# A change to a kernel

A Trainium2 kernel in raw Bass. Each change is traced through the code before it is run; then its result is given, and at the end why.

## The inputs

From the reference program:

~~~python
D_MODEL = 1024
BATCH = 1
SEQ = 512
DEPTH = 2
GRID_W = 64
CTX_LEN = 256
N_MIXERS = 2
N_RET_LAYERS = (DEPTH + 1) // 2
N_CONV_LAYERS = DEPTH // 2
RET_HEADS = 4
RET_QK_DIM = D_MODEL // RET_HEADS
RET_V_DIM = 2 * RET_QK_DIM
RET_QK_TOTAL = RET_HEADS * RET_QK_DIM
RET_V_TOTAL = RET_HEADS * RET_V_DIM
RET_IN_DIM = 2 * RET_QK_TOTAL + 2 * RET_V_TOTAL
RET_CHUNK = 128
ROPE_AXES = (64, 96, 96)
ROPE_THETA = 10000.0
CONV_WIDTH = 31
N_EXPERTS = 64
TOP_K = 8
N_GROUPS = 8
TOPK_GROUPS = 4
EXPERT_DIM = 256
SHARED_DIM = 256
ROUTE_SCALE = 2.5
MOE_BLOCK = 128
NORM_EPS = 1e-6
LN_EPS = 1e-5
kernel_name = 'hybrid_retention_conformer_moe_dit'
_drawn_inputs = setup_inputs
def setup_inputs(seed: int = 0) -> dict:
    key = jax.random.key(seed)
    ks = jax.random.split(key, 32)
    def nrm(k, shape, scale):
        return jax.random.normal(k, shape, jnp.float32) * scale
    D = D_MODEL
    p = 1.0 - 2.0 ** (-5.0 - np.arange(RET_HEADS))
    decay_base = jnp.asarray(np.log(p / (1.0 - p)), jnp.float32)
    return {
        'x': nrm(ks[0], (BATCH, SEQ, D), 1.0),
        'c': nrm(ks[1], (BATCH, D), 1.0),
        'ctx': nrm(ks[2], (BATCH, CTX_LEN, D), 1.0),
        'c_ctx': nrm(ks[3], (D,), 1.0),
        'mod_w': nrm(ks[4], (DEPTH, D, 6 * D), 0.5 * D ** -0.5),
        'mod_b': nrm(ks[5], (DEPTH, 6 * D), 0.02),
        'norms': 1.0 + nrm(ks[6], (DEPTH, 4, D), 0.05),
        'ret_w_in': nrm(ks[7], (N_RET_LAYERS, D, RET_IN_DIM), D ** -0.5),
        'ret_w_out': nrm(ks[8], (N_RET_LAYERS, RET_V_TOTAL, D), RET_V_TOTAL ** -0.5),
        'ret_decay': decay_base[None, None, :] + nrm(ks[9], (N_RET_LAYERS, 2, RET_HEADS), 0.1),
        'conv_w1': nrm(ks[10], (N_CONV_LAYERS, D, 2 * D), D ** -0.5),
        'conv_b1': nrm(ks[11], (N_CONV_LAYERS, 2 * D), 0.02),
        'conv_dw': nrm(ks[12], (N_CONV_LAYERS, CONV_WIDTH, D), CONV_WIDTH ** -0.5),
        'conv_b_dw': nrm(ks[13], (N_CONV_LAYERS, D), 0.02),
        'conv_ln_g': 1.0 + nrm(ks[14], (N_CONV_LAYERS, D), 0.05),
        'conv_ln_b': nrm(ks[15], (N_CONV_LAYERS, D), 0.02),
        'conv_w2': nrm(ks[16], (N_CONV_LAYERS, D, D), D ** -0.5),
        'conv_b2': nrm(ks[17], (N_CONV_LAYERS, D), 0.02),
        'moe_router': nrm(ks[18], (DEPTH, D, N_EXPERTS), D ** -0.5),
        'moe_bias': nrm(ks[19], (DEPTH, N_EXPERTS), 0.01),
        'moe_w1': nrm(ks[20], (DEPTH, N_EXPERTS, D, EXPERT_DIM), D ** -0.5),
        'moe_w3': nrm(ks[21], (DEPTH, N_EXPERTS, D, EXPERT_DIM), D ** -0.5),
        'moe_w2': nrm(ks[22], (DEPTH, N_EXPERTS, EXPERT_DIM, D), EXPERT_DIM ** -0.5),
        'shared_w1': nrm(ks[23], (DEPTH, D, SHARED_DIM), D ** -0.5),
        'shared_w3': nrm(ks[24], (DEPTH, D, SHARED_DIM), D ** -0.5),
        'shared_w2': nrm(ks[25], (DEPTH, SHARED_DIM, D), SHARED_DIM ** -0.5),
    }
def setup_inputs(seed=0):
    import zlib
    import numpy as np
    out = dict(_drawn_inputs(seed))
    spreads = {}
    factors = {'conv_b1': 3.302, 'conv_ln_b': 3.652, 'conv_b2': 2.819}
    for name, (base, spread) in spreads.items():
        noise = np.random.default_rng([zlib.crc32(name.encode()), seed]).standard_normal(out[name].shape)
        drawn = base * np.exp(spread * noise) if base else spread * noise
        out[name] = __import__('jax').numpy.asarray(drawn.astype(out[name].dtype))
    for name, factor in factors.items():
        out[name] = (out[name] * factor).astype(out[name].dtype)
    return out
~~~

## The kernel

This version passes the check below. Parts that the changes do not touch are left out, as marked.

~~~python
from contextlib import ExitStack
import numpy as np
import concourse.bass as bass
from concourse import mybir
ALU = mybir.AluOpType
ACT = mybir.ActivationFunctionType
AX = mybir.AxisListType
F32 = mybir.dt.float32
I32 = mybir.dt.int32
ds = bass.ds
P = 128
D = 1024
KT = D // P
SEQ = 512
# ... lines 15 to 20 left out
W = 512
MODW = 6 * D
# ... lines 23 to 28 left out
F = 256
# ... lines 30 to 37 left out
C_ID = 0
# ... lines 39 to 48 left out
C_DUMP = C_EPS + 2
C_ONEPLUS = C_DUMP + 1
C_ALL = C_ONEPLUS + 4
MOD_PARTS = [(0, 0, 3, 1, (None, 0, 1)), (0, 3, 3, 1, (None, 2, 3)), (1, 0, 2, 1, (None, 0)), (1, 2, 4, 2, (1, None, 2, 3))]
DB = D // P
def shape_constants():
# ... lines 55 to 62 left out
    at = np.arange(SEQ)
# ... lines 64 to 78 left out
    for part, (_, _, _, scale, _) in enumerate(MOD_PARTS):
        c[:, C_ONEPLUS + part] = r // DB == scale
    return c
class Steps:
    def __init__(self, eng, sem):
        self.eng, self.sem, self.n = eng, sem, 0
# ... lines 85 to 88 left out
    def then(self, ins):
        self.eng.wait_ge(self.sem, self.done(ins))
def peeled(eng, n):
    yield 0
    with eng.Fori(1, n) as i:
        yield i
def after(eng, sem, n):
    if not isinstance(n, int) or n > 0:
        eng.wait_ge(sem, n)
def build(nc, x, c, ctx, c_ctx, mod_w, mod_b, norms, ret_w_in, ret_w_out, ret_decay,
# ... lines 99 to 101 left out
    with ExitStack() as stack:
        def sem(name):
# ... lines 104 to 109 stand in the diff
        cst = sb("cst", C_ALL)
        h = sb("h", NT * D)[:, :].rearrange("p (j d) -> p j d", j=NT)
        modb = sb("modb", MODW)[:, :].rearrange("p (r d) -> p r d", r=6)
        uT = sb("uT", KT * SEQ)[:, :].rearrange("p (t n) -> p t n", t=KT)
        ring_all = sb("ring", 4 * KT * W)
        ring = [ring_all[:, s * KT * W:(s + 1) * KT * W] for s in range(4)]
# ... lines 116 to 118 left out
        ps = stack.enter_context(nc.psum_tensor("ps", [P, 8, W], F32))
        ident = cst[:, C_ID:C_ID + P]
        ones = cst[:, C_ONE:C_ONE + P]
        cos = cst[:, C_COS:C_COS + SEQ + CTX]
        sin = cst[:, C_SIN:C_SIN + SEQ + CTX]
        eps_norm = cst[:, C_EPS:C_EPS + 1]
        eps_ln = cst[:, C_EPS + 1:C_EPS + 2]
# ... lines 126 to 133 left out
        c_act = col[:, 112:128].rearrange("p (t r) -> p t r", r=2)
        def view(off, n):
            assert off + n <= arena_cols
            return arena[:, off:off + n]
# ... lines 138 to 151 left out
        otmp = modb[:, 0:2, :].rearrange("p r d -> p (r d)")[:, BAND:BAND + SEQ]
# ... lines 153 to 165 stand in the diff
        chp = view(9472, 8 * 36).rearrange("p (c k) -> p c k", c=KT)
# ... lines 167 to 188 left out
        at = 14336
# ... lines 190 to 195 left out
        bias = small(64)
# ... lines 197 to 232 left out
        s_cact = sem("c_silu")
# ... lines 234 to 240 stand in the diff
        s_nrms, s_nu, s_ntp, s_ncp = (sem(n) for n in ("norm_rms", "norm_u", "norm_turned", "norm_uT"))
        class Norm:
            def __init__(self, stage, tile):
                self.stage, self.tile = stage, tile
# ... lines 245 to 258 left out
        s_cag, s_csg, s_zin = sem("conv_glu_product"), sem("conv_gate"), sem("conv_glu")
# ... lines 260 to 264 left out
        class MoeFixed:
            def __init__(self, t):
                self.wr, self.bias = sem(t + "router_in"), sem(t + "bias_in")
                self.urow = [sem(t + f"u_stored{s}") for s in range(2)]
                self.logit, self.score = sem(t + "logits"), sem(t + "scores")
                self.sel, self.cnt, self.nblk = sem(t + "selected"), sem(t + "counts"), sem(t + "blocks")
                self.pos, self.started, self.blk = sem(t + "slots"), sem(t + "started"), sem(t + "block_experts")
                self.ctrl = sem(t + "control")
                self.zero, self.zeroed = sem(t + "zero"), sem(t + "spare_rows_zeroed")
                self.oh, self.list, self.tok = sem(t + "one_hots"), sem(t + "lists"), sem(t + "token_index")
                self.init = sem(t + "sums_started")
                self.sums = [sem(t + f"sums_in{j}") for j in range(NT)]
                self.sw = sem(t + "shared_in")
                self.sup, self.ssg, self.sh = sem(t + "shared_up"), sem(t + "shared_silu"), sem(t + "shared_h")
                self.sy, self.sacc = sem(t + "shared_y"), sem(t + "shared_sum")
                self.tail = sem(t + "blocks_done")
        class MoeLoop:
            def __init__(self, t):
                self.w1 = [sem(t + f"w1_in{s}") for s in range(2)]
                self.w3 = [sem(t + f"w3_in{s}") for s in range(2)]
                self.w2 = [sem(t + f"w2_in{s}") for s in range(2)]
                self.idx = sem(t + "index")
                self.xg = [sem(t + f"x_gathered{s}") for s in range(2)]
                self.xt = sem(t + "x_turned")
                self.xc = sem(t + "xT")
                self.g1 = sem(t + "gate_product")
                self.up = sem(t + "up_product")
                self.sg = sem(t + "gate_silu")
                self.hm = sem(t + "expert_h")
                self.ht = sem(t + "expert_h_turned")
                self.hc = sem(t + "expert_hT")
                self.y = sem(t + "expert_y")
                self.yc = sem(t + "expert_y_copied")
                self.yo = sem(t + "expert_y_added")
        mf = MoeFixed("moe_")
        mo = [MoeLoop(f"moe{i}_") for i in range(2)]
        s_out = sem("out_stored")
        win = ret_w_in[0].rearrange("(p t) n -> p t n", t=KT)
        wqk = ring[0].rearrange("p (t n) -> p t n", t=KT)
        wv = ring[1].rearrange("p (t n) -> p t n", t=KT)
        wg = ring[2].rearrange("p (t n) -> p t n", t=KT)
        wo = [r.rearrange("p (c n) -> p c n", c=4) for r in ring]
        wo_dram = ret_w_out[0].rearrange("(h c p) n -> h p c n", h=HEADS, p=P)
        panel = [r.rearrange("p (t n) -> p t n", t=KT) for r in ring]
        half_panel = [ring[3][:, s * KT * F:(s + 1) * KT * F].rearrange("p (t n) -> p t n", t=KT) for s in range(2)]
        def load_mod_rows(q, part):
            layer, first, _, _, norm_of = MOD_PARTS[part]
            b = mod_part[part]
            cols = slice(first * D, (first + len(norm_of)) * D)
            q.dma_start(b.bias, mod_b[layer, cols].rearrange("(b n) -> b n", n=P)).then_inc(s_mbias[part % 2], 16)
            for row, w in enumerate(norm_of):
# ... lines 316 to 323 stand in the diff
        def _(sp):
            sp.dma_start(c_raw[:, 0, :], c[0].rearrange("(p t) -> p t", t=KT)).then_inc(s_c, 16)
            sp.dma_start(c_raw[:, 1, :], c_ctx.rearrange("(p t) -> p t", t=KT)).then_inc(s_c, 16)
            def mod_panel(n):
                if n >= 3:
                    sp.wait_ge(s_mps, n - 2)
                sp.dma_start(panel[n % 3], mod_w_p[0][:, :, n * W:(n + 1) * W]).then_inc(s_mw[n % 3], 16)
            for n in range(3):
                mod_panel(n)
            sp.dma_start(cst[:, :], consts).then_inc(s_const, 16)
            for part in range(2):
                load_mod_rows(sp, part)
# ... lines 336 to 342 left out
            sp.wait_ge(s_mout, 32)
            sp.dma_start(cmod.rearrange("p r d -> p (r d)"), mod_rows[0, 1, 0:2 * D].partition_broadcast(P)).then_inc(s_cmod, 16)
            sp.dma_start(modb[:, 0:3, :].rearrange("p r d -> p (r d)"), mod_rows[0, 0, 0:3 * D].partition_broadcast(P)).then_inc(s_modm, 16)
            for n in range(9, 12):
                mod_panel(n)
            sp.wait_ge(s_mps, 12)
            for hd in peeled(sp, HEADS):
                after(sp, s_kc, hd)
                sp.dma_start(wqk[:, :, 0:DK], win[:, :, ds(hd * DK, DK)]).then_inc(s_wqk, 16)
                sp.dma_start(wqk[:, :, DK:2 * DK], win[:, :, ds(hd * DK + D, DK)]).then_inc(s_wqk, 16)
                after(sp, s_v, hd * KEYT)
                sp.dma_start(wv, win[:, :, ds(hd * DV + 2 * D, DV)]).then_inc(s_wv, 16)
                after(sp, s_g, hd * 4)
                sp.dma_start(wg, win[:, :, ds(hd * DV + 4 * D, DV)]).then_inc(s_wg, 16)
            sp.wait_ge(s_mout, 48)
            sp.dma_start(modb[:, 3:6, :].rearrange("p r d -> p (r d)"), mod_rows[0, 0, 3 * D:6 * D].partition_broadcast(P)).then_inc(s_modf, 16)
# ... lines 359 to 366 left out
            def moe(i, mixer, mixer_y):
# ... lines 368 to 370 left out
                sp.dma_start(bias, moe_bias[i].partition_broadcast(P)).then_inc(mf.bias, 16)
# ... lines 372 to 386 left out
                def load(s, b):
                    e = sp.value_load(ctrl[0:1, ds(b, 1)] if not isinstance(b, int) else ctrl[0:1, b:b + 1], min_val=0, max_val=NE - 1)
                    w1, w3, w2 = expert(s)
                    sp.dma_start(w1, moe_w1[i].rearrange("e (p t) f -> p e (t f)", t=KT)[:, ds(e, 1), :].rearrange("p e (t f) -> p (e t) f", t=KT)).then_inc(m.w1[s], 16)
                    sp.dma_start(w3, moe_w3[i].rearrange("e (p t) f -> p e (t f)", t=KT)[:, ds(e, 1), :].rearrange("p e (t f) -> p (e t) f", t=KT)).then_inc(m.w3[s], 16)
                    return w2, e
                def load2(s, w2, e):
                    sp.dma_start(w2, moe_w2[i].rearrange("e (p f) d -> p e (f d)", f=FT)[:, ds(e, 1), :].rearrange("p e (f d) -> p (e f) d", f=FT)).then_inc(m.w2[s], 16)
# ... lines 395 to 398 left out
                if i == 0:
                    sp.wait_ge(s_mout, 64)
# ... lines 401 to 416 left out
            for s in (0, 2, 1, 3):
                sp.dma_start(panel[s], cw1[:, :, s * W:(s + 1) * W]).then_inc(s_cw1[s], 16)
# ... lines 419 to 425 left out
            for s in range(2):
                sp.dma_start(panel[2 * s], cw2[:, :, s * W:(s + 1) * W]).then_inc(s_cw2[s], 16)
            load_mod_rows(sp, 3)
            sp.wait_ge(s_cag, KT)
            for n in range(8):
                if n >= 2:
                    sp.wait_ge(s_mps, 20 + n - 1)
                sp.dma_start(panel[1 + 2 * (n % 2)], mod_w_p[1][:, :, 2 * D + n * W:2 * D + (n + 1) * W]).then_inc(s_mw[n % 2], 16)
            sp.wait_ge(s_mout, 80)
            sp.dma_start(modb[:, 2:6, :].rearrange("p r d -> p (r d)"), mod_rows[1, 0, 2 * D:6 * D].partition_broadcast(P)).then_inc(s_modf, 16)
# ... lines 436 to 438 left out
                sp.dma_start(out[0, j * P:(j + 1) * P, :], h[:, j, :]).then_inc(s_out, 16)
# ... lines 440 to 445 stand in the diff
                    pool.wait_ge(s_mps, 12 + n - 1)
                pool.dma_start(half_panel[n % 2], mod_w_p[1][:, :, n * F:(n + 1) * F]).then_inc(s_mwh[n % 2], 16)
            def moe(i, mixer):
                m = mo[i]
# ... lines 450 to 455 stand in the diff
                pool.wait_ge(mf.ctrl, i + 1)
                pairs = pool.value_load(ctrl[0:1, BLOCKS:BLOCKS + 1], min_val=1, max_val=PAIRS)
                def column(at, table, b, n):
                    colb = table[:, b:b + 1] if isinstance(b, int) else table[:, ds(b, 1)]
                    pool.tensor_copy(idx_col[:, at:at + 1], colb).then_inc(m.idx, 1)
# ... lines 461 to 485 left out
                pool.wait_ge(m.yo, pairs * 32)
# ... lines 487 to 492 stand in the diff
            st = Steps(act, s_act)
            def rms(ns, tiles, src, junk, ready):
# ... lines 495 to 497 left out
                act.activation(sd[:, 0:tiles], ss[:, 0:tiles], ACT.Sqrt, bias=eps_norm, scale=1.0 / D).then_inc(ns, 1)
            def to_uT(ns, tiles, dst):
                for j in range(tiles):
                    act.wait_ge(s_ntp, ns.tile + j + 1)
                    act.activation(dst[:, :, j * P:(j + 1) * P],
                                   ps[:, 2 * (j % 2):2 * (j % 2) + 2, :].rearrange("p b (t n) -> p (b t) n", n=P), ACT.Copy)\
# ... lines 504 to 516 stand in the diff
            act.wait_ge(s_const, 16)
            act.wait_ge(s_ctx, 16)
            rms(s_nrms, 2, lambda j: ctx_x[:, j, :], junk, lambda j: None)
            to_uT(n_ctx, 2, uTc)
# ... lines 521 to 527 stand in the diff
                act.activation(band, band, ACT.Exp).then_inc(s_bexp, 1)
                after(act, s_o, hd * 4)
                for m in range(KEYT):
                    after(act, s_v, hd * KEYT + (m + 1))
                    act.activation(V[:, m, :], ps[:, 5 + m % 3, :], ACT.Copy).then_inc(s_vc, 1)
# ... lines 533 to 540 left out
                act.activation(orstd, ps[:, 3, :], ACT.Sqrt, bias=eps_norm, scale=1.0 / DV).then_inc(s_ord, 1)
# ... lines 542 to 545 left out
            def moe(i, mixer):
                m = mo[i]
# ... lines 548 to 553 stand in the diff
                    act.wait_ge(mf.sup, i * 2 * FT + f + 1)
                    act.activation(sgs[:, f, :], ps[:, f, :], ACT.Silu).then_inc(mf.ssg, 1)
                for j in range(NT):
                    act.wait_ge(mf.sy, i * 2 * NT + 2 * j + 2)
# ... lines 558 to 564 stand in the diff
                for it in peeled(act, pairs):
                    for s in range(2):
                        after(act, m.g1, it * 2 + (s + 1))
                        act.activation(ex_g[:, s, :], ps[:, 0, 0:F], ACT.Silu).then_inc(m.sg, 1)
                        after(act, m.ht, it * 2 + (s + 1))
                        act.activation(ex_hT[:, s], ps[:, 4, 0:F].rearrange("p (f n) -> p f n", f=FT), ACT.Copy).then_inc(m.hc, 1)
                        after(act, m.y, it * 2 + (s + 1))
                        after(act, m.yo, it * 32 + (s - 1) * 16 if not isinstance(it, int) else 0)
                        act.activation(yb[:, s, :], ps[:, 5:7, :].rearrange("p b n -> p (b n)"), ACT.Copy,
                                       scale=wslot[:, ds(it * 2 + s, 1)] if not isinstance(it, int) else wslot[:, s:s + 1]).then_inc(m.yc, 1)
# ... lines 575 to 578 left out
            to_uT(n_mix[1], NT, uT)
            act.wait_ge(s_ccolp, 1)
            act.activation(chp, ps[:, 4, 0:KT * 36].rearrange("p (c k) -> p c k", c=KT), ACT.Copy).then_inc(s_ccol, 1)
            act.wait_ge(s_ccol, 1)
            for cc in range(KT):
                act.wait_ge(s_cag, cc + 1)
# ... lines 585 to 591 stand in the diff
                act.wait_ge(s_lcen, cc + 1)
# ... lines 593 to 596 left out
            act.activation(lrs, ps[:, 5, :], ACT.Sqrt, bias=eps_ln, scale=1.0 / D).then_inc(s_lsd, 1)
            for cc in range(KT):
                act.wait_ge(s_lnx, cc + 1)
                act.activation(zin[:, cc, 0:SEQ], cacc[:, cc, :], ACT.Silu, bias=chp[:, cc, 33:34], scale=chp[:, cc, 32:33])\
# ... lines 601 to 605 left out
        def _(pe):
            def turn(ns, tiles, src, first):
                for j in range(tiles):
# ... lines 609 to 611 left out
                    for t in range(KT):
# ... lines 613 to 646 stand in the diff
                for e in range(2):
                    for t in range(KT):
                        last = pe.matmul(ps[:, e, :], wqk[:, t, 0:DK].rearrange("p (m e) -> p e m", e=2)[:, e, :], uT[:, t, :],
# ... lines 650 to 652 left out
                for e in range(2):
                    for t in range(KT):
                        last = pe.matmul(ps[:, 2 + e, :], wqk[:, t, DK:2 * DK].rearrange("p (m e) -> p e m", e=2)[:, e, :], uT[:, t, :],
# ... lines 656 to 700 left out
            for j in range(NT):
                for half in range(2):
                    for cc in range(4 * HEADS):
                        pe.wait_ge(s_wo[cc // 4], 16)
                        last = pe.matmul(ps[:, 2 * j + half, :], yT[:, cc, j * P:(j + 1) * P], wo[cc // 4][:, cc % 4, half * W:(half + 1) * W],
                                         start=(cc == 0), stop=(cc == 4 * HEADS - 1))
                last.then_inc(s_y, 1)
            def moe(i, mixer):
# ... lines 709 to 721 stand in the diff
                                         start=(t == 0), stop=(t == KT - 1))
# ... lines 723 to 725 left out
                for wi, w in enumerate((w1, w3)):
                    for f in range(FT):
                        for t in range(KT):
                            last = pe.matmul(ps[:, 2 * wi + f, :], w[:, t, :].rearrange("p (m f) -> p f m", f=FT)[:, f, :], uT[:, t, :],
# ... lines 730 to 735 stand in the diff
                pe.wait_ge(mf.nblk, i * 2 + 2)
                for j in range(NT):
                    pe.matmul(ps[:, 5, j * NE:(j + 1) * NE], nblk_b[0:NE, :], cst[0:NE, C_TRI:C_TRI + NE], start=True, stop=False)
                    for jj in range(j):
                        pe.matmul(ps[:, 5, j * NE:(j + 1) * NE], ones, sel[:, jj, :], start=False, stop=False)
                    last = pe.matmul(ps[:, 5, j * NE:(j + 1) * NE], cst[:, C_TRI:C_TRI + P], sel[:, j, :], start=False, stop=True)
                last.then_inc(mf.pos, 1)
                pe.matmul(ps[0:NE, 6, 0:1], cst[0:NE, C_TRII:C_TRII + NE], cnt[0:NE, 4:5], start=True, stop=True).then_inc(mf.started, 1)
# ... lines 744 to 747 left out
                for j in range(NT):
                    if j >= 2:
                        pe.wait_ge(mf.sacc, i * NT + j - 1)
                    for half in range(2):
                        for f in range(FT):
# ... lines 753 to 760 stand in the diff
                        last = pe.matmul(ps[:, 7, 0:2 * BLOCKS], oh_r[:, j % 2, k, :], oh_b[:, j % 2, k].rearrange("p w b -> p (w b)"),
# ... lines 762 to 766 left out
                def turn_x(s, n, part):
                    if part == 0:
                        after(pe, m.xg[s], n)
                    for t in range(4 * part, 4 * part + 4):
                        last = pe.transpose(ps[:, 2 + t // 4, (t % 4) * P:(t % 4 + 1) * P],
                                            xg[:, s, :].rearrange("n (p t) -> n t p", t=KT)[:, t, :], ident)
                    if part == 1:
# ... lines 774 to 776 left out
                for it in peeled(pe, pairs):
                    for s in range(2):
# ... lines 779 to 798 left out
                        for half in range(2):
                            for f in range(FT):
                                last = pe.matmul(ps[:, 5 + half, :], ex_hT[:, s, f, :], w2[:, f, half * W:(half + 1) * W],
# ... lines 802 to 807 left out
            for cc in range(KT):
                last = pe.transpose(ps[:, 4, cc * 36:(cc + 1) * 36], chrow[0:36, cc * P:(cc + 1) * P], ident[0:36, 0:36])
            last.then_inc(s_ccolp, 1)
            for cc in range(KT):
                if cc >= 2:
                    pe.wait_ge(s_zin, cc - 1)
                for gate in range(2):
                    s = 2 * gate + cc // 4
                    pe.wait_ge(s_cw1[s], 16)
                    for t in range(KT):
# ... lines 818 to 826 stand in the diff
                last = pe.matmul(ps[:, 4, :], ones, cacc[:, cc, :], start=(cc == 0), stop=(cc == KT - 1))
# ... lines 828 to 834 left out
            for j in range(NT):
                if j >= 2:
                    pe.wait_ge(s_y, NT + j - 1)
                for half in range(2):
                    for cc in range(KT):
                        last = pe.matmul(ps[:, 2 * (j % 2) + half, :], zin[:, cc, j * P:(j + 1) * P], panel[2 * half][:, cc, :],
# ... lines 841 to 843 left out
        @block.vector
# ... lines 845 to 862 stand in the diff
                st.then(dve.reciprocal(rs[:, 0:tiles], sd[:, 0:tiles]))
                for j in range(tiles):
# ... lines 865 to 867 left out
                    dve.tensor_tensor(dst(j), dst(j), shift, ADD).then_inc(s_nu, 1)
            def residual(key, src, gate, tmp):
                dve.wait_ge(s_yrms, h_base[key] // (2 * NT) + 1)
                st.then(dve.reciprocal(rs[:, 0:NT], sd[:, 0:NT]))
                for j in range(NT):
                    if j >= 1:
                        dve.wait_ge(s_h, h_base[key] + 2 * j)
# ... lines 875 to 881 stand in the diff
            dve.wait_ge(s_log, 2)
            z, d2, r2, sv, s2, q = dec_t[1], dec_t[2], dec_t[3], dec_t[4], dec_t[5], dec_t[0]
            st.then(dve.tensor_scalar(d2, z, 2.0, None, ADD))
# ... lines 885 to 888 left out
            for k in (13, 11, 9, 7, 5, 3):
                st.then(dve.scalar_tensor_tensor(q, q, 1.0 / k, s2, ADD, MUL))
            st.then(dve.scalar_tensor_tensor(q, q, 1.0, sv, ADD, MUL))
            st.then(dve.tensor_scalar(d2, dec, 0.0, None, MIN))
            st.then(dve.scalar_tensor_tensor(r2, q, -2.0, d2, MUL, ADD))
            st.then(dve.tensor_copy(lgf, r2[:, 0:4]))
            st.then(dve.tensor_scalar(nlgb, r2[:, 4:8], -1.0, None, MUL))
# ... lines 896 to 901 stand in the diff
            norm_modulate(n_mix[0], NT, lambda j: h[:, j, :], modb[:, 1, :], modb[:, 0, :], lambda j: ubuf[:, j % 2, :],
                          lambda j: dve.wait_ge(s_ntp, n_mix[0].tile + j - 1))
# ... lines 904 to 910 stand in the diff
            for hd in peeled(dve, HEADS):
                st.n = hd * per_head + base
                after(dve, s_sc, hd * KEYT)
                st.then(dve.tensor_scalar(band, pos, 0.0, lgf[:, ds(hd, 1)], MAX, MUL))
                bt = rot.rearrange("p i n -> p (i n)")[:, 0:BAND]
                after(dve, s_o, hd * 4)
                st.then(dve.tensor_scalar(bt, pos, 0.0, nlgb[:, ds(hd, 1)], MIN, MUL))
                dve.tensor_tensor(band, band, bt, ADD).then_inc(s_band, 1)
                after(dve, s_bexp, hd + 1)
                st.then(dve.tensor_tensor(band[:, 640:640 + P], band[:, 640:640 + P], ident, ADD))
                for m in range(2):
                    last = dve.tensor_tensor(dctx[:, m, :], band[:, 640 - P * (m - 2):640 - P * (m - 2) + SEQ],
                                             band[:, 640 - P * (m + 4):640 - P * (m + 4) + SEQ], ADD)
# ... lines 924 to 926 left out
                for signal, a, b, cs, dst in (
                    (s_q, ps[:, 0, :], ps[:, 1, :], slice(0, SEQ), qT),
                    (s_k, ps[:, 2, :], ps[:, 3, :], slice(0, SEQ), kT[:, :, 0:SEQ]),
                    (s_kc, ps[:, 4, 0:CTX], ps[:, 4, CTX:2 * CTX], slice(SEQ, SEQ + CTX), kT[:, :, SEQ:SEQ + CTX]),
                ):
# ... lines 932 to 941 left out
                    dve.tensor_tensor(dst[:, 1, :], rot[:, 2, 0:n], rot[:, 3, 0:n], ADD).then_inc(s_qkr, 1)
# ... lines 943 to 951 left out
                for cc in range(4):
# ... lines 953 to 956 left out
                    dve.tensor_tensor(yT[:, ds(hd * 4 + cc, 1), :].rearrange("p o n -> p (o n)"), otmp, sgT[:, cc, :], MUL).then_inc(s_yT, 1)
            st.n = base + HEADS * per_head
            residual("ret", lambda j: ps[:, 2 * j:2 * j + 2, :].rearrange("p b n -> p (b n)"), modb[:, 2, :], junk)
            def moe(i, mixer):
# ... lines 961 to 963 left out
                def free(j):
                    dve.wait_ge(s_ntp, n_moe[i].tile + j - 1)
# ... lines 966 to 972 stand in the diff
                dve.wait_ge(mf.bias, i * 16 + 16)
                st.then(dve.tensor_tensor(biased, score, bias.unsqueeze(1).to_broadcast([P, NT, NE]), ADD))
# ... lines 975 to 978 left out
                st.then(dve.tensor_tensor(gsx[:, :, 0:NG], gtop[:, :, :, 0], gtop[:, :, :, 1], ADD))
# ... lines 980 to 988 left out
                for j in range(NT):
                    st.done(dve.tensor_tensor(rep[:, j].rearrange("p (g k) -> p g k", g=NG), biased[:, j].rearrange("p (g k) -> p g k", g=NG),
                                              gmask[:, j].unsqueeze(2).to_broadcast([P, NG, PER]), MUL))
# ... lines 992 to 1008 left out
                dve.tensor_reduce(cnt[0:NE, 4:5], cnt[0:NE, 0:4], AX.X, ADD).then_inc(mf.nblk, 1)
# ... lines 1010 to 1013 left out
                dve.tensor_scalar(started[0:NE, 0:BLOCKS], cst[0:NE, C_IOTA:C_IOTA + BLOCKS], cnt[0:NE, 6:7], None, ALU.is_ge).then_inc(mf.started, 1)
# ... lines 1015 to 1025 left out
                dve.tensor_scalar(ctrl[0:1, BLOCKS:BLOCKS + 1], ps[0:1, 6, 256:257], 0.5, 0.25, MUL, ADD).then_inc(mf.ctrl, 1)
# ... lines 1027 to 1047 left out
                for j in range(NT):
# ... lines 1049 to 1056 left out
                    dve.tensor_scalar(oh, oh, cst[:, C_TOK + j:C_TOK + j + 1], None, MUL).then_inc(mf.oh, 1)
# ... lines 1058 to 1062 left out
                dve.tensor_scalar(tok_idx, ps[:, 7, 0:BLOCKS], -1.0, 0.0, ADD, MAX).then_inc(mf.tok, 1)
# ... lines 1064 to 1069 left out
                for it in peeled(dve, pairs):
                    for s in range(2):
                        after(dve, m.sg, it * 2 + (s + 1))
                        after(dve, m.up, it * 2 + (s + 1))
                        dve.tensor_tensor(ex_h[:, s, :], ps[:, 1, 0:F], ex_g[:, s, :], MUL).then_inc(m.hm, 1)
# ... lines 1075 to 1084 left out
            for cc in range(KT):
                dve.wait_ge(s_csg, cc + 1)
                dve.scalar_tensor_tensor(zin[:, cc, HALO:HALO + SEQ], ps[:, 2 * (cc % 2), :], chp[:, cc, 34:35], sgate[:, cc % 2, :], ADD, MUL)\
                    .then_inc(s_zin, 1)
            dve.wait_ge(s_zin, KT)
# ... lines 1090 to 1092 left out
            for pr in peeled(dve, KT // 2):
                st.n = pr * per + base
                for k in range(TAPS):
                    for u in range(2):
                        z_ = zin[:, ds(pr * 2 + u, 1), k:k + SEQ].rearrange("p o n -> p (o n)")
                        a_ = cacc[:, ds(pr * 2 + u, 1), :].rearrange("p o n -> p (o n)")
                        w_ = chp[:, ds(pr * 2 + u, 1), k:k + 1].rearrange("p o n -> p (o n)")
                        if k == 0:
                            b_ = chp[:, ds(pr * 2 + u, 1), TAPS:TAPS + 1].rearrange("p o n -> p (o n)")
                            ins = dve.tensor_scalar(a_, z_, w_, b_, MUL, ADD)
                        else:
                            after(dve, s_dve, st.n - (0 if k == TAPS - 1 and u else 1))
                            ins = dve.scalar_tensor_tensor(a_, z_, w_, a_, MUL, ADD)
                        if k < TAPS - 1:
                            st.done(ins)
# ... lines 1108 to 1114 stand in the diff
            dve.wait_ge(s_lsd, 1)
# ... lines 1116 to 1121 left out
            for j in range(NT):
                dve.wait_ge(s_cy, j + 1)
                dve.tensor_tensor(ybuf[:, j, :], ps[:, 2 * (j % 2):2 * (j % 2) + 2, :].rearrange("p b n -> p (b n)"), b2row, ADD)\
# ... lines 1125 to 1141 left out
~~~

## The check

Each version is built for the chip and then run in the instruction-level simulator with its race detector on. The run must end, and the outputs must be finite and agree with the reference within bounds. A version can fail by a data race, a semaphore race, a deadlock, NaN or inf, wrong values, a read of memory that it has not written, or a refusal by the build. The simulator fills memory that was never written with NaN and refuses most reads of bytes that still belong to an earlier tile. The race detector takes semaphore waits and drains, with what follows from them, as order. Queue order serves between TensorE's matmuls and transposes, except in the row-tile case below; on another engine it does not order a compute instruction's write after an earlier compute instruction's read, whatever the distance. It also counts as data races, when nothing orders them, two engines on one PSUM bank and 32-partition quadrant, reads included; two matmuls from different row tiles of one tiling mode into one bank and quadrant; and two Pool instructions in which different Q7 cores both read or both write the same 16 partitions, the cores being counted from each operand's start partition. A wait on an engine's compute instruction covers its earlier compute instructions. Most reads of SBUF or PSUM bytes last written under another tensor's name are refused, padding included.

## Change 1, to the kernel above

~~~diff
--- before.py
+++ after.py
@@ -104,6 +104,7 @@
             return stack.enter_context(nc.semaphore(name))
         def sb(name, cols, dt=F32):
             return stack.enter_context(nc.sbuf_tensor(name, [P, cols], dt))
+        mod_raw = nc.dram_tensor("mod_raw", [2, 2, MODW], F32, kind="Internal").ap()
         mod_rows = nc.dram_tensor("mod_rows", [2, 2, MODW], F32, kind="Internal").ap()
         u_rows = [nc.dram_tensor(f"u_rows{i}", [SEQ, D], F32, kind="Internal").ap() for i in range(2)]
         sum_rows = nc.dram_tensor("sum_rows", [SEQ + P, D], F32, kind="Internal").ap()
@@ -153,13 +154,13 @@
         V = ring[3][:, 0:KEYT * W].rearrange("p (m n) -> p m n", m=KEYT)
         dctx = ring[3][:, KEYT * W:KT * W].rearrange("p (m n) -> p m n", m=2)
         class ModBuffers:
-            def __init__(self, at, blocks, conds):
+            def __init__(self, at, blocks, conds, products):
                 self.bias, self.norm = view(at, P)[0:blocks], view(at + P, P)[0:blocks]
                 self.rows = view(at + 2 * P, conds * P).rearrange("p (r n) -> p r n", r=conds)[0:blocks]
-                self.cols = view(at + (2 + conds) * P, blocks * conds).rearrange("p (b r) -> p b r", r=conds)
-        mod_part = [ModBuffers(12800, 24, 2), ModBuffers(13500, 24, 1),
-                    ModBuffers(5184, 16, 1),
-                    ModBuffers(17952, 32, 1)]
+                self.blocks, self.conds, self.products = blocks, conds, products[0:conds, 0:blocks * P]
+        mod_part = [ModBuffers(12800, 24, 2, ring[3]), ModBuffers(13312, 24, 1, view(4096, 3072)),
+                    ModBuffers(5184, 16, 1, view(0, 2048)),
+                    ModBuffers(17952, 32, 1, uT.rearrange("p t n -> p (t n)"))]
         zin = view(0, KT * (SEQ + 2 * HALO)).rearrange("p (c n) -> p c n", c=KT)
         cacc = view(4352, 4096).rearrange("p (c n) -> p c n", c=KT)
         sgate = view(8448, 1024).rearrange("p (s n) -> p s n", s=2)
@@ -234,7 +235,8 @@
         s_mw = [sem(f"mod_panel_in{s}") for s in range(3)]
         s_mwh = [sem(f"mod_half_panel_in{s}") for s in range(2)]
         s_mbias = [sem(f"mod_bias_norms_in{s}") for s in range(2)]
-        s_mps, s_mcol, s_mturn, s_mrow, s_mout = (sem(n) for n in ("mod_product", "mod_columns", "mod_turned", "mod_rows", "mod_stored"))
+        s_mps, s_mcp, s_mraw, s_mback, s_mrow, s_mout = (sem(n) for n in ("mod_product", "mod_copied", "mod_products_stored", "mod_blocks_in",
+                                                                          "mod_rows", "mod_stored"))
         s_modm, s_modf, s_cmod = sem("mod_mixer_in"), sem("mod_ffn_in"), sem("ctx_mod_in")
         s_dve, s_act, s_pool = sem("dve_steps"), sem("act_steps"), sem("pool_steps")
         s_log = sem("decay_exp")
@@ -316,8 +318,8 @@
                 src = consts[0:DB, C_ONE:C_ONE + P] if w is None else norms[layer, w].rearrange("(b n) -> b n", n=P)
                 q.dma_start(b.norm[row * DB:(row + 1) * DB, :], src).then_inc(s_mbias[part % 2], 16)
         mod_in = [64, 64, 64 + 48, 64 + 80]
-        mod_panels = [6, 12, 20, 28]
-        mod_rows_n = [2, 3, 4, 5]
+        mod_copied = [6, 12, 16, 24]
+        mod_conds = [2, 3, 4, 5]
         mod_w_p = [mod_w[i].rearrange("(p t) n -> p t n", t=KT) for i in range(2)]
         block = stack.enter_context(nc.Block())
         @block.sync
@@ -440,6 +442,21 @@
             sp.wait_ge(s_out, 16 * NT)
         @block.gpsimd
         def _(pool):
+            def mod_store(part):
+                layer, first, _, _, norm_of = MOD_PARTS[part]
+                cols = slice(first * D, (first + len(norm_of)) * D)
+                b = mod_part[part]
+                pool.wait_ge(s_mcp, mod_copied[part])
+                for cond in range(b.conds):
+                    pool.dma_start(mod_raw[layer, cond:cond + 1, cols], b.products[cond:cond + 1, :]).then_inc(s_mraw, 16)
+                pool.wait_ge(s_mraw, 16 * mod_conds[part])
+                for cond in range(b.conds):
+                    pool.dma_start(b.rows[:, cond, :], mod_raw[layer, cond, cols].rearrange("(b n) -> b n", n=P)).then_inc(s_mback, 16)
+                pool.wait_ge(s_mrow, mod_conds[part])
+                for cond in range(b.conds):
+                    pool.dma_start(mod_rows[layer, cond, cols].rearrange("(b n) -> b n", n=P), b.rows[:, cond, :]).then_inc(s_mout, 16)
+            mod_store(0)
+            mod_store(1)
             pool.wait_ge(s_y, NT)
             for n in range(8):
                 if n >= 2:
@@ -450,6 +467,7 @@
                 pool.wait_ge(s_h, h_base[mixer] + 2 * NT)
                 if i == 0:
                     pool.memset(zero, 0.0).then_inc(mf.zero, 1)
+                    mod_store(2)
                 pool.wait_ge(mf.tok, i + 1)
                 for s in range(2):
                     pool.wait_ge(mf.urow[s], i * 32 + 32)
@@ -487,6 +505,7 @@
                 pool.wait_ge(m.xc, pairs * 2 + 1)
                 pool.sem_inc(mf.tail, 1)
             moe(0, "ret")
+            mod_store(3)
             moe(1, "conv")
         @block.scalar
         def _(act):
@@ -504,13 +523,6 @@
                         .then_inc(s_ncp, 1)
             act.wait_ge(s_c, 32)
             act.activation(c_act.rearrange("p t r -> p r t"), c_raw, ACT.Silu).then_inc(s_cact, 1)
-            def store_mod(part):
-                layer, first, rows, _, _ = MOD_PARTS[part]
-                for cond in range(2 if part == 0 else 1):
-                    act.wait_ge(s_mrow, mod_rows_n[part])
-                    act.dma_start(mod_rows[layer, cond, first * D:(first + rows) * D].rearrange("(b n) -> b n", n=P), mod_part[part].rows[:, cond, :])\
-                        .then_inc(s_mout, 16)
-            store_mod(0)
             act.wait_ge(s_decay, 16)
             act.wait_ge(s_log, 1)
             act.activation(dec_t[1], dec_t[0], ACT.Exp, scale=-1.0).then_inc(s_log, 1)
@@ -521,7 +533,6 @@
             act.wait_ge(s_x, 16)
             rms(s_nrms, NT, lambda j: h[:, j, :], junk, lambda j: None)
             to_uT(n_mix[0], NT, uT)
-            store_mod(1)
             act.wait_ge(s_mout, 48)
             for hd in peeled(act, HEADS):
                 after(act, s_band, hd + 1)
@@ -548,6 +559,10 @@
                 act.wait_ge(s_h, h_base[mixer] + 2 * NT)
                 rms(s_nrms, NT, lambda j: h[:, j, :], mjunk, lambda j: None)
                 to_uT(n_moe[i], NT, uT)
+                if i == 0:
+                    for n in range(4):
+                        act.wait_ge(s_mps, 12 + 2 * n + 2)
+                        act.activation(mod_part[2].products[:, n * W:(n + 1) * W], ps[0:1, 4 + n, :], ACT.Copy).then_inc(s_mcp, 1)
                 act.wait_ge(mf.logit, i + 1)
                 act.activation(score, ps[:, 4, 0:NT * NE].rearrange("p (j e) -> p j e", j=NT), ACT.Sigmoid).then_inc(mf.score, 1)
                 for f in range(FT):
@@ -558,7 +573,6 @@
                     act.activation(macc[:, j, :], ps[:, 2 * (j % 2):2 + 2 * (j % 2), :].rearrange("p b n -> p (b n)"), ACT.Copy)\
                         .then_inc(mf.sacc, 1)
                 if i == 0:
-                    store_mod(2)
                     act.wait_ge(s_mout, 64)
                 act.wait_ge(mf.ctrl, i + 1)
                 pairs = act.value_load(ctrl[0:1, BLOCKS:BLOCKS + 1], min_val=1, max_val=PAIRS)
@@ -585,7 +599,9 @@
                 if cc >= 2:
                     act.wait_ge(s_zin, cc - 1)
                 act.activation(sgate[:, cc % 2, :], ps[:, 2 * (cc % 2) + 1, :], ACT.Sigmoid, bias=chp[:, cc, 35:36]).then_inc(s_csg, 1)
-            store_mod(3)
+            for n in range(8):
+                act.wait_ge(s_mps, 20 + n + 1)
+                act.activation(mod_part[3].products[:, n * W:(n + 1) * W], ps[0:1, 6 + n % 2, :], ACT.Copy).then_inc(s_mcp, 1)
             act.wait_ge(s_lmu, 1)
             act.activation(mu, ps[:, 4, :], ACT.Copy, scale=1.0 / D).then_inc(s_lmuc, 1)
             for cc in range(KT):
@@ -613,34 +629,25 @@
                         last = pe.transpose(ps[:, 2 * (j % 2) + t // 4, (t % 4) * P:(t % 4 + 1) * P],
                                             src(j).rearrange("n (p t) -> n t p", t=KT)[:, t, :], ident)
                     last.then_inc(s_ntp, 1)
-            def mod_product(slots, n, blocks, conds, out, loaded, count):
-                for s, w in enumerate(slots):
-                    pe.wait_ge(loaded[s], count)
-                    for b in range(blocks):
-                        for t in range(KT):
-                            last = pe.matmul(ps[:, out, ds(((n * len(slots) + s) * blocks + b) * conds, conds)], w[:, t, b * P:(b + 1) * P],
-                                             c_act[:, t, 0:conds], start=(t == 0), stop=(t == KT - 1))
-                    last.then_inc(s_mps, 1)
-            def mod_turn(part, bank):
-                pe.wait_ge(s_mcol, part + 1)
-                b = mod_part[part]
-                blocks, conds = b.cols.shape[1], b.cols.shape[2]
-                for cond in range(conds):
-                    last = pe.transpose(ps[0:blocks, bank, cond * P:(cond + 1) * P], b.cols[:, :, cond], ident)
-                last.then_inc(s_mturn, 1)
+            def mod_product(w, loaded, count, conds, out):
+                after(pe, loaded, count)
+                for t in range(KT):
+                    last = pe.matmul(out[0:conds, :], c_act[:, t, 0:conds], w[:, t, :], start=(t == 0), stop=(t == KT - 1))
+                last.then_inc(s_mps, 1)
             pe.wait_ge(s_cact, 1)
-            with pe.Fori(0, 2) as n:
-                mod_product(panel[0:3], n, 4, 2, 4, s_mw, n * 16 + 16)
+            for n in range(9):
+                if n >= 3:
+                    pe.wait_ge(s_mcp, n - 2)
+                mod_product(panel[n % 3], s_mw[n % 3], n // 3 * 16 + 16, 2 if n < 6 else 1, ps[:, 4 + n % 3, :])
             pe.wait_ge(s_const, 16)
-            mod_turn(0, 5)
-            mod_product(panel[0:3], 0, 4, 1, 6, s_mw, 48)
             turn(n_ctx, 2, lambda j: ubuf[:, j % 2, :], True)
             pe.wait_ge(s_ncp, n_ctx.tile + 2)
             turn(n_mix[0], NT, lambda j: ubuf[:, j % 2, :], True)
             pe.wait_ge(s_ncp, n_mix[0].tile + NT)
-            mod_product(panel[0:3], 1, 4, 1, 6, s_mw, 64)
-            mod_turn(1, 7)
-            pe.wait_ge(s_mrow, 3)
+            for n in range(9, 12):
+                pe.wait_ge(s_mcp, n - 2)
+                mod_product(panel[n % 3], s_mw[n % 3], n // 3 * 16 + 16, 1, ps[:, 4 + n % 3, :])
+            pe.wait_ge(s_mcp, 12)
             for hd in peeled(pe, HEADS):
                 after(pe, s_wqk, hd * 32 + 32)
                 after(pe, s_sc, hd * KEYT)
@@ -709,13 +716,13 @@
                 m = mo[i]
                 pe.wait_ge(s_h, h_base[mixer] + 2 * NT)
                 if i == 0:
-                    with pe.Fori(0, 4) as n:
-                        mod_product(half_panel, n, 2, 1, 6, s_mwh, n * 16 + 16)
+                    for n in range(8):
+                        mod_product(half_panel[n % 2], s_mwh[n % 2], n // 2 * 16 + 16, 1, ps[:, 4 + n // 2, n % 2 * F:(n % 2 + 1) * F])
                 turn(n_moe[i], NT, lambda j: mubuf[:, j % 2, :], False)
-                if i == 0:
-                    mod_turn(2, 7)
                 pe.wait_ge(s_ncp, n_moe[i].tile + NT)
                 pe.wait_ge(mf.wr, i * 16 + 16)
+                if i == 0:
+                    pe.wait_ge(s_mcp, 13)
                 for j in range(NT):
                     for t in range(KT):
                         last = pe.matmul(ps[:, 4, j * NE:(j + 1) * NE], uT[:, t, j * P:(j + 1) * P], wr[:, t, :],
@@ -730,6 +737,8 @@
                                              start=(t == 0), stop=(t == KT - 1))
                         last.then_inc(mf.sup, 1)
                 pe.wait_ge(mf.sel, i * NT + NT)
+                if i == 0:
+                    pe.wait_ge(s_mcp, 16)
                 for j in range(NT):
                     last = pe.matmul(ps[0:NE, 4, 256:257], sel[:, j, :], ones[:, 0:1], start=(j == 0), stop=(j == NT - 1))
                 last.then_inc(mf.cnt, 1)
@@ -753,8 +762,6 @@
                             last = pe.matmul(ps[:, 2 * (j % 2) + half, :], hsT[:, f, j * P:(j + 1) * P], w2[:, f, half * W:(half + 1) * W],
                                              start=(f == 0), stop=(f == FT - 1))
                         last.then_inc(mf.sy, 1)
-                if i == 0:
-                    pe.wait_ge(s_mrow, 4)
                 for j in range(NT):
                     pe.wait_ge(mf.oh, i * NT + j + 1)
                     for k in range(TOPK):
@@ -818,9 +825,11 @@
                         last = pe.matmul(ps[:, 2 * (cc % 2) + gate, :], panel[s][:, t, (cc % 4) * P:(cc % 4 + 1) * P], uT[:, t, :],
                                          start=(t == 0), stop=(t == KT - 1))
                 last.then_inc(s_cag, 1)
-            with pe.Fori(0, 4) as n:
-                mod_product(panel[1::2], n, 4, 1, 6, s_mw, n * 16 + 80)
-            mod_turn(3, 7)
+            pe.wait_ge(s_zin, KT)
+            for n in range(8):
+                if n >= 2:
+                    pe.wait_ge(s_mcp, 16 + n - 1)
+                mod_product(panel[1 + 2 * (n % 2)], s_mw[n % 2], n // 2 * 16 + 80, 1, ps[:, 6 + n % 2, :])
             pe.wait_ge(s_ccol, 1)
             for cc in range(KT):
                 pe.wait_ge(s_tap, 2 * (cc // 2) + 2)
@@ -845,18 +854,19 @@
         def _(dve):
             st = Steps(dve, s_dve)
             MUL, ADD, SUB, MAX, MIN = ALU.mult, ALU.add, ALU.subtract, ALU.max, ALU.min
-            def mod_finish(part, out, bank):
+            def mod_copy(part, panels):
                 b = mod_part[part]
-                blocks, conds = b.cols.shape[1], b.cols.shape[2]
-                dve.wait_ge(s_mps, mod_panels[part])
-                dve.tensor_copy(b.cols.rearrange("p b r -> p (b r)"), ps[:, out, 0:blocks * conds]).then_inc(s_mcol, 1)
+                for n in panels:
+                    dve.wait_ge(s_mps, 6 * part + n + 1)
+                    dve.tensor_copy(b.products[:, n * W:(n + 1) * W], ps[0:b.conds, 4 + n % 3, :]).then_inc(s_mcp, 1)
+            def mod_finish(part):
+                b = mod_part[part]
                 dve.wait_ge(s_const, 16)
                 dve.wait_ge(s_mbias[part % 2], mod_in[part])
-                dve.wait_ge(s_mturn, part + 1)
-                st.then(dve.tensor_tensor(b.rows, ps[0:blocks, bank, 0:conds * P].rearrange("p (r n) -> p r n", r=conds),
-                                          b.bias.unsqueeze(1).to_broadcast([blocks, conds, P]), ADD))
-                for cond in range(conds):
-                    dve.scalar_tensor_tensor(b.rows[:, cond, :], b.rows[:, cond, :], cst[0:blocks, C_ONEPLUS + part:C_ONEPLUS + part + 1],
+                dve.wait_ge(s_mback, 16 * mod_conds[part])
+                st.then(dve.tensor_tensor(b.rows, b.rows, b.bias.unsqueeze(1).to_broadcast([b.blocks, b.conds, P]), ADD))
+                for cond in range(b.conds):
+                    dve.scalar_tensor_tensor(b.rows[:, cond, :], b.rows[:, cond, :], cst[0:b.blocks, C_ONEPLUS + part:C_ONEPLUS + part + 1],
                                              b.norm, ADD, MUL).then_inc(s_mrow, 1)
             def norm_modulate(ns, tiles, src, scale, shift, dst, free):
                 dve.wait_ge(s_nrms, ns.stage + 1)
@@ -875,7 +885,8 @@
                     dve.scalar_tensor_tensor(tmp, src(j), rs[:, j:j + 1], gate, MUL, MUL).then_inc(s_h, 1)
                     dve.wait_ge(s_h, h_base[key] + 2 * j + 1)
                     dve.tensor_tensor(h[:, j, :], h[:, j, :], tmp, ADD).then_inc(s_h, 1)
-            mod_finish(0, 4, 5)
+            mod_copy(0, range(6))
+            mod_finish(0)
             dve.wait_ge(s_decay, 16)
             st.then(dve.tensor_scalar(dec_t[1], dec, -1.0, None, MUL))
             dve.tensor_tensor(dec_t[0], dec, dec_t[1], MAX).then_inc(s_log, 1)
@@ -896,6 +907,7 @@
             dve.wait_ge(s_cmod, 16)
             dve.wait_ge(s_ctx, 16)
             norm_modulate(n_ctx, 2, lambda j: ctx_x[:, j, :], cmod[:, 1, :], cmod[:, 0, :], lambda j: ubuf[:, j % 2, :], None)
+            mod_copy(1, range(3))
             dve.wait_ge(s_ntp, n_ctx.tile + 2)
             dve.wait_ge(s_x, 16)
             dve.wait_ge(s_modm, 16)
@@ -904,7 +916,8 @@
             dve.wait_ge(s_nu, n_mix[0].tile + NT)
             dve.wait_ge(s_ntp, n_mix[0].tile + NT)
             dve.wait_ge(s_const, 16)
-            mod_finish(1, 6, 7)
+            mod_copy(1, range(3, 6))
+            mod_finish(1)
             pos = cst[:, C_POS:C_POS + BAND]
             per_head = 3 + 2 + 12 + 1 + 4
             base = st.n
@@ -966,7 +979,7 @@
                     dve.wait_ge(mf.urow[j % 2], i * (32) + 16)
                 norm_modulate(n_moe[i], NT, lambda j: h[:, j, :], modb[:, 4, :], modb[:, 3, :], lambda j: mubuf[:, j % 2, :], free)
                 if i == 0:
-                    mod_finish(2, 6, 7)
+                    mod_finish(2)
                 st.done(dve.memset(gsx[:, :, NG:NG + 4], -MARK))
                 st.done(dve.memset(grep[:, :, 4:8], -MARK))
                 dve.wait_ge(mf.score, i + 1)
@@ -1108,7 +1121,7 @@
                         else:
                             ins.then_inc(s_tap, 1)
             st.n = base + KT // 2 * per
-            mod_finish(3, 6, 7)
+            mod_finish(3)
             dve.wait_ge(s_lmuc, 1)
             for cc in range(KT):
                 dve.tensor_tensor(cacc[:, cc, :], cacc[:, cc, :], mu, SUB).then_inc(s_lcen, 1)
~~~

### Trace

1. Hunks in order.
   - New DRAM tensor `mod_raw` [2,2,6144].
   - `ModBuffers` drops `cols` and gains `products`: `ring[3]`, `view(4096, 3072)`, `view(0, 2048)`, flattened `uT`. Part 1's base moves from 13500 to 13312.
   - Semaphores `s_mcol` and `s_mturn` go; `s_mcp`, `s_mraw` and `s_mback` come.
   - Tables become `mod_copied = [6, 12, 16, 24]` and `mod_conds = [2, 3, 4, 5]`.
   - Pool gains `mod_store(0..3)`; ACT loses `store_mod` and gains PSUM copies for parts 2 and 3.
   - PE: `mod_product` makes the condition rows the output partitions (banks 4-6, 4-7, 6-7); `mod_turn` goes; waits change.
   - DVE: `mod_copy`, and a new `mod_finish`.

2. Are the operands legal? The stationary operand is `c_act[:, t, 0:conds]`, [128, 2 or 1]. The moving operand is `w[:, t, :]`, 512 or 256 columns. The output is `out[0:conds, :]`, fp32, at most one 2 KiB bank, starting at partition 0. The Trainium skill's PSUM page limits one matmul to one bank, and this fits. The contraction over `(p t)` matches `c_raw` and `mod_w_p`. Copies out of PSUM are on DVE and ACT, and every DMA touches SBUF or DRAM only. Sizes: part 0 needs 24*128 = 3072 of `ring[3]`'s 4096 columns; part 3 needs 32*128 = 4096, exactly KT*SEQ. All legal.

3. Parts 0 and 1 on PE. For n = 0, 1, 2 the banks are 4, 5, 6 with no wait and no earlier user. At n = 3, `pe.wait_ge(s_mcp, n - 2)` asks for 1, the DVE copy of panel 0 out of bank 4. At n = 6 it asks for 4 (panel 3, bank 4); at n = 8, for 6 (panel 5, bank 6). At n = 9 it asks for 7, which is `mod_copy(1, range(3))`'s first copy, of panel 6; at n = 11, for 9. Then `pe.wait_ge(s_mcp, 12)` precedes the head loop's use of bank 4. Loads: `n // 3 * 16 + 16` gives 16, 32, 48, 64 on `s_mw[n % 3]`. Slot reuse on SP waits for `s_mps` n-2, the product of panel n-3. No bank is overwritten unread.

4. Can the start-up cycle? DVE copies 0-5 (mcp 6). Pool stores two rows (mraw 32) and loads blocks (mback 32). `mod_finish(0)` waits for 32 and makes two `s_mrow` increments; pool waits for 2 and makes mout 32. SP then loads `cmod` and `modb`, and issues panels 9-11. PE reaches panel 9 after both turns, which need DVE's two `norm_modulate` calls. Between them, `mod_copy(1, range(3))` needs mps 7-9, made before PE's first turn. `mod_copy(1, range(3, 6))` needs mps 10-12. Pool needs mcp 12, then mraw 48, mback 48, mrow 3, mout 48, which ACT awaits. The chain is acyclic on the printed lines; SP's lines 336 to 342, where panels 3-8 presumably load, are left out.

5. Does a DMA completion count mix transfers? Part 0 puts two DMAs on `s_mraw`, and the wait is for 32, their whole total. Part 1 adds its 16 only after that wait. `s_mback` and `s_mout` follow the same cumulative sums. The DMA page warns that an intermediate value names no bytes; every wait here is at a full total. `s_mcp` has two producers, DVE to 12 and ACT from 13. ACT's first copy follows mps 14, which PE makes after waiting for mcp 12, so they are ordered.

6. When are products released? `mod_finish(part)` waits for `s_mback`, whose DMA starts after pool has seen `s_mraw`, so the read of `products` is over. Part 0's `ring[3]` is later written by V (ACT, after mout 48) and by `dctx` (DVE, after mback 48). Both are covered. In `mod_finish` the bias add goes through `st.then` before the in-place multiply, and pool's store waits for `s_mrow`.

7. Part 1's products lie in arena columns 4096-7167, partition 0. Does the first copy overwrite something that DVE's context `norm_modulate` still reads, such as `cmod` or `ctx_x`? No DVE wait on `s_nu` stands between them, and DVE queue order would not order that write after the read. The placements of `ctx_x`, `cmod`, `ubuf` and `junk` are in lines left out, so this cannot be settled. The moved base is settled: bias, norm and rows end at 13696, inside the former parts' span, and part 0 ends at 13312 exactly.

8. Part 2 on PE, after `s_h`, whose full count means DVE has finished reading all eight y banks. Product n goes to bank `4 + n // 2`, half `n % 2`. Product 1's `start` clears the bits of bank 4, but product 0's group is complete and the data stays, as the PSUM page says. ACT waits for 14, 16, 18, 20 and copies banks 4-7; the turn uses banks 0-3 meanwhile. Logits write bank 4 after mcp 13. Counts, positions and started use banks 4-6 after mcp 16, and the same wait covers bank 7, so the removed `s_mrow` 4 wait is replaced.

9. Part 2 progress: PE makes mps 20 before the turns. ACT finishes `to_uT`, then copies. Pool, after `memset(zero)`, runs `mod_store(2)`; DVE sits in `mod_finish(2)` for mback 64. Pool's earlier duty, eight half panels, needs only mps up to 19. `act.wait_ge(s_mout, 64)` is met by pool. ACT writes arena 0-2047; if `mubuf` lay there, the u-row stores could still be reading it. Its address is in omitted lines, so no finding follows.

10. Part 3. PE waits for `s_zin` KT, then products alternate banks 6 and 7; at n = 2 it asks for mcp 17, at n = 7 for 22. Loads are 80, 96, 112, 128 on `s_mw[n % 2]`, each having reached 64 from four earlier panels. ACT's write into `uT` follows mps 21, after PE's last conv read of `uT`. SP's panel waits, 21 to 26, match one increment per product. Earlier bank 6 reads by ACT precede its conv `to_uT`, which PE has awaited.

11. Could moe(1)'s `to_uT` overwrite `uT` under the store? DVE's `mod_finish(3)` waits for mback 80 before the layer norm and residual, and ACT waits for that `s_h`. Closed. Pool's `mod_store(3)` lies between the two moe calls, where nothing it needs depends on moe(1). The rows at 18208-18335 are now written by DMA during the taps; what else lives there is not printed.

12. Values: raw row `cond`, columns `first*D` onward, is re-read as `(b n) -> b n`, matching the bias and norm blocks; part 0's condition 1 comes from partition 1. The arithmetic is unchanged. `DVE` step counts keep one `st` step per finish.

13. Weighing: counts, banks and release chains close. The riskiest access is the unwaited DVE copy into arena 4096-7167, which no printed line closes, followed by ACT's copy into arena 0-2047; either would be a data race if live buffers overlap. The riskiest printed access, `uT` reuse, is closed by `dve.wait_ge(s_mback, 16 * mod_conds[part])`. The forecast is a pass, with a data race as the alternative.

Verdict before the run: it passes the check (chance of passing: 69 in 100).

### Result

The version passed the check.

## Why change 1 passed

A near version failed with a data race:

~~~text
PsumBankConflict: PSUM bank conflict (core 0): PE WRITE(ps) and the earlier DVE READ(ps) both use PSUM bank 4, partitions 0-31, and nothing orders them: the earlier instruction is DVE instruction #45 and engine PE is only synchronized with DVE instructions through #44.
Prior Instruction I-3530 : DVE TensorCopy wait:S[mod_product]>=10 out=[dt.float32@arena_set+5632:[[18700, 1], [1, 512]]] in=[dt.float32@ps_set+2048:[[4096, 1], [1, 512]]]  update:S[mod_copied]++1
[cut]
~~~

From that version to this one:

~~~diff
--- before.py
+++ after.py
@@ -648,4 +648,5 @@
                 pe.wait_ge(s_mcp, n - 2)
                 mod_product(panel[n % 3], s_mw[n % 3], n // 3 * 16 + 16, 1, ps[:, 4 + n % 3, :])
+            pe.wait_ge(s_mcp, 12)
             for hd in peeled(pe, HEADS):
                 after(pe, s_wqk, hd * 32 + 32)
~~~

The easiest place to break is the exit from the panels of part 1. Panels 9, 10 and 11 go to banks 4, 5 and 6, and DVE's `mod_copy(1, range(3, 6))` reads them back. The head loop then reuses bank 4: DVE's rotation reads `ps[:, 4, 0:CTX]` there for `s_kc`. PE's own wait at n = 11 asks only for `s_mcp` 9, the copy of panel 8, and SP's wait for the head weights is on `s_mps` 12, products rather than copies. The line that closes it is `pe.wait_ge(s_mcp, 12)`.

The near version lacks only that line. Its message names a DVE copy waiting for `S[mod_product]>=10`, into arena 5632 = 4096 + 3 * 512, which is panel 9's copy out of bank 4, unordered with a PE write. PE was synchronized through DVE #44, the instruction just before that copy: likely the last shift add of the second `norm_modulate`, which stands between panel 8's copy and panel 9's and which PE's turn needs. The PE writer is not printed; likely it is the context-key product of the head loop.

The kernel before the change was protected by `pe.wait_ge(s_mrow, 3)`, which followed DVE's last read. The rule is in the check's text and the PSUM page: two engines on one bank and quadrant must be ordered, reads included.

On a chip. No chip run of this version is shown, and a pass in the simulator leaves that open.

The trace in hindsight. Step 3 decided it: it names `pe.wait_ge(s_mcp, 12)` ahead of the head loop's use of bank 4, the very line the near version lacks. Step 13 instead ranked the arena copies as the riskiest.

Step 9 is false in one number: "needs only mps up to 19". The wait is `12 + n - 1`, and n = 7 gives 18; the conclusion stands.

Steps 7, 9 and 11 rested on buffer placements in left-out lines. The pass settles, for the simulator, that the copies into arena 4096-7167 and 0-2047 and the rows at 18208-18335 raise no race. Step 4 presumed SP's unprinted loads of panels 3 to 8.

To carry over. When products move to PSUM banks that a later loop reuses, check that the writer waits for the last copy out of those banks, not only for the copy that its last product needed.
